# A change to a kernel

A Trainium2 kernel in Tile. Each change is traced through the code before it is run; then its result is given, and at the end why.

## The inputs

From the reference program:

~~~python
D_MODEL = 1024
BATCH = 1
SEQ = 4096
DEPTH = 1
D_MIX = D_MODEL
D_ATTN = D_MIX // 2
D_POOL = D_MIX - D_ATTN
HEAD_DIM = 64
N_Q_HEADS = D_ATTN // HEAD_DIM
N_KV_HEADS = 2
Q_PER_KV = N_Q_HEADS // N_KV_HEADS
D_KV = N_KV_HEADS * HEAD_DIM
WINDOW = 128
BLOCK = 128
N_BUCKETS = 32
MAX_DISTANCE = 128
POOL_WINDOWS = (2, 4, 8, 16)
N_POOL_GROUPS = len(POOL_WINDOWS)
POOL_GROUP = D_POOL // N_POOL_GROUPS
D_IN = 2 * D_ATTN + 2 * D_KV + 2 * D_POOL
EPS = 1e-6
NEG = -1e30
kernel_name = "hymba_bidir_swa_pool_hybrid"
_drawn_inputs = setup_inputs
def setup_inputs(seed: int = 0) -> dict:
    key = jax.random.key(seed)
    ks = jax.random.split(key, 10)
    f32 = jnp.float32
    x = jax.random.normal(ks[0], (BATCH, SEQ, D_MODEL), f32)
    pre_norm_g = 1.0 + 0.05 * jax.random.normal(ks[1], (DEPTH, D_MODEL), f32)
    w_in = jax.random.normal(ks[2], (DEPTH, D_MODEL, D_IN), f32) * D_MODEL ** -0.5
    rel_bias = 0.5 * jax.random.normal(ks[3], (N_BUCKETS, N_Q_HEADS), f32)
    attn_sink = 0.5 * jax.random.normal(ks[4], (DEPTH, N_Q_HEADS), f32)
    pool_w = jax.random.normal(ks[5], (DEPTH, N_POOL_GROUPS, POOL_GROUP, POOL_GROUP), f32) * POOL_GROUP ** -0.5
    pool_scale = 1.0 + 0.1 * jax.random.normal(ks[6], (DEPTH, D_POOL), f32)
    w_out = jax.random.normal(ks[7], (DEPTH, D_MIX, D_MODEL), f32) * D_MIX ** -0.5
    post_norm_g = 1.0 + 0.05 * jax.random.normal(ks[8], (DEPTH, D_MODEL), f32)
    return {"x": x, "pre_norm_g": pre_norm_g, "w_in": w_in, "rel_bias": rel_bias,
            "attn_sink": attn_sink, "pool_w": pool_w, "pool_scale": pool_scale,
            "w_out": w_out, "post_norm_g": post_norm_g}
def setup_inputs(seed=0):
    import zlib
    import numpy as np
    out = dict(_drawn_inputs(seed))
    spreads = {}
    factors = {'attn_sink': 8.0}
    for name, (base, spread) in spreads.items():
        noise = np.random.default_rng([zlib.crc32(name.encode()), seed]).standard_normal(out[name].shape)
        drawn = base * np.exp(spread * noise) if base else spread * noise
        out[name] = __import__('jax').numpy.asarray(drawn.astype(out[name].dtype))
    for name, factor in factors.items():
        out[name] = (out[name] * factor).astype(out[name].dtype)
    return out
~~~

## The kernel

This version passes the check below. Parts that the changes do not touch are left out, as marked.

~~~python
from contextlib import ExitStack
import numpy as np
import concourse.bass as bass
import concourse.tile as tile
from concourse import mybir
from concourse._compat import with_exitstack
F32 = mybir.dt.float32
F16 = mybir.dt.float16
BF16 = mybir.dt.bfloat16
I32 = mybir.dt.int32
AF = mybir.ActivationFunctionType
ALU = mybir.AluOpType
PSUM = bass.MemoryType.PSUM
DRAM = bass.MemoryType.DRAM
P = 128
S = 4096
D = 1024
# ... lines 18 to 20 left out
NB = S // P
# ... lines 22 to 30 left out
B_K, B_V, B_Q = 0, 1, 2
SB = 12
O11, O12, O21, O22, OT1, OT2, OT4, OT3 = range(8)
HK = KT // 2
UT = 2 * P
NU = S // UT
# ... lines 37 to 44 left out
class Steps:
# ... lines 46 to 67 left out
    def run(self):
        n_steps = len(self.steps)
        users = [[] for _ in range(n_steps)]
        open_deps = []
        for n, s in enumerate(self.steps):
# ... lines 73 to 84 left out
        while left:
            best = None
            for e, ns in waiting.items():
                if ns:
                    t = max(free[e], min(ready[n] for n in ns))
                    if best is None or t < best[0]:
# ... lines 91 to 96 left out
            _, us, _, _, _, _, dma = self.steps[n]
# ... lines 98 to 109 left out
        self.begun, self.end = begun, max(free.values())
        for n in sorted(range(n_steps), key=lambda n: (begun[n], n)):
            _, _, _, fn, args, _, _ = self.steps[n]
            fn(*args)
@with_exitstack
def hybrid_layer(ctx: ExitStack, tc, io, out):
    nc = tc.nc
    ctx.enter_context(nc.allow_low_precision("float16 pairs that carry a float32"))
    const = ctx.enter_context(tc.tile_pool(name="const", bufs=1))
    comm = ctx.enter_context(tc.tile_pool(name="comm", bufs=2))
    dram = ctx.enter_context(tc.tile_pool(name="dram", bufs=1, space=DRAM))
    gemm = ctx.enter_context(tc.tile_pool(name="gemm", bufs=1, space=PSUM))
# ... lines 122 to 136 left out
    gaf = const.tile([P, 1], F32, name="gaf")
# ... lines 138 to 152 left out
    x_scr = dram.tile([NU, P, 2, 2, HK, UT], F16, name="x_scr")
    yp_scr = dram.tile([NB, P, 4, P], F32, name="yp_scr")
    ga_scr = dram.tile([NB, P, 4, P], F32, name="ga_scr")
# ... lines 156 to 177 left out
    with ExitStack() as actx:
# ... lines 179 to 208 left out
        for q, places in ((GP, (4, 5, 6, 7, 6, 3, 20, 2)), (UU, (12, 13, 14, 15, 14, 11, 0, 10)),
                          (GA, (16, 17, 18, 19, 18, 8, 1, 9))):
            for op, i in enumerate(places):
# ... lines 212 to 243 left out
        def t_scalar(eng, out, in0, s1, op0, s2=None, op1=None):
            if op1 is None:
# ... lines 246 to 255 left out
        def square(m, i, src):
# ... lines 257 to 265 left out
        x_blk = [io["x"][b * P : (b + 1) * P, :] for b in range(NB)]
# ... lines 267 to 275 left out
        def tok(u):
            return slice(u * UT, u * UT + UT)
# ... lines 278 to 298 left out
        def gain_scale():
            m2 = comm.tile([P, 1], F32, name="m2", tag="m2")
            V.tensor_reduce(out=m2, in_=bc.pop("g"), axis=mybir.AxisListType.X, op=ALU.max)
# ... lines 302 to 314 left out
        def first_sum():
            bc["s"] = spread_tile(2, 1)
            for i in range(2):
                nc.tensor.matmul(
                    bc["s"][:, i : i + 1], xsq[:, 3, 0, i * P : (i + 1) * P], onesf[:, 0:1],
                    start=(i == 0), stop=True, skip_group_check=True,
                )
        def first_eps():
            t_scalar(V, ssq[0][:, 0:2], bc.pop("s"), EPS, ALU.add)
# ... lines 324 to 327 left out
        def spread(m, i):
            nc.tensor.matmul(
                bc[m][:, i * P : (i + 1) * P], rs4[:, i : i + 1].to_broadcast([P, P]), ident,
                start=True, stop=True, skip_group_check=True,
# ... lines 332 to 340 left out
        def norm(m, c, b, ts=slice(0, T)):
# ... lines 342 to 347 left out
        def b_out(m, c, v, u=None):
            x = xb[m % 2][:, :, :, v, c, :]
            return x.rearrange("p u b t -> p b u t") if u is None else x[:, u]
        def b_in(m, c, u=None):
            n = n_view(m, c)
            return n.rearrange("p b (u t) -> p b u t", u=2) if u is None else n[:, :, tok(u)]
# ... lines 354 to 378 left out
        do("POOL", 0.8, -3, first_root, slice(0, 2), r=["mhalf", "ssq0"], w=["rs0"])
        for i, t, k in ((2, xn1, "xn"), (3, NT[:, 2 * D : 3 * D], "ts")):
            ld(-2.5 + 0.1 * i, t, x_blk[i], 0.5, w=[k])
            do("ACT", 1.3, 14 + 0.1 * i, square, 0, i, t, w=[k, f"ssq0.{i}"])
        do("POOL", 1.0, -3, root, 0, slice(2, 4), r=["mhalf", "ssq0.2", "ssq0.3"], w=["rs1"])
# ... lines 384 to 417 left out
        def w_norm(z, group, i, n, b):
            if i == 0:
                n2_t[group] = psa.tile([P, n, P], F32, name=f"n2{group}", tag=f"n2{b}")
            for k in range(KT):
                nc.tensor.matmul(
                    n2_t[group][:, i], ones16, sqt[z][:, k * P : (k + 1) * P], start=(k == 0),
                    stop=(k == KT - 1), skip_group_check=True,
                )
        def w_scale(group, cols):
            scale_pow(sw[:, cols], n2_t.pop(group), 1e-20, W_SCALE)
# ... lines 428 to 431 left out
        def norms(keys, last, views, reads, group, cols):
            n, b = len(views), turn("n2")
            for i, (key, view, r) in enumerate(zip(keys, views, reads)):
# ... lines 435 to 438 left out
            do("DVE", 1.5, last, w_scale, group, cols, r=["gs"], w=[f"n2{b}", f"sw{group}"])
# ... lines 440 to 456 left out
        def plain_weights(q, scales, groups, keys):
            for i, op in enumerate((A11, A12, A21, A22)):
                pair(q, op, i, scales[i // 2], keys[i], groups[i // 2])
        def sum_weights(q, scale, group, key, step, eng, again=False):
# ... lines 461 to 466 left out
            if again:
                for n, op in enumerate((A11, A12, A22)):
# ... lines 469 to 479 left out
        norms([5, 5], 5, [tile_view(GP, i) for i in (0, 1)], [tile_keys(GP, i) for i in (0, 1)],
              "ga", slice(0, 2))
        norms([13, 13], 13, [tile_view(GP, i) for i in (2, 3)], [tile_keys(GP, i) for i in (2, 3)],
              "gb", slice(2, 4))
        def gp_gates():
            w_gates(cg0, slice(0, 4))
        def gp_flags():
# ... lines 487 to 491 left out
            w_gates(cg[:, 0:4], slice(0, 4))
# ... lines 493 to 495 left out
        plain_weights(GP, (sw[:, 0:1], sw[:, 2:3]), ("ga", "gb"), (9.5, 12.5, 16.0, 17.0))
        bank_t = {}
        y_n = [0]
        def bank(name, tag):
            if tag == "v":
                return psa.tile([P, 2, 2 * P], F32, name=name, tag="v")
            return gemm.tile([P, 2, 2 * P], F32, name=name, tag=f"acc{tag}")
        def mult(b, q, op, x, first, last, ks=range(HK)):
            for k in ks:
                for s in range(2):
                    for wv, xv in ((0, 0), (1, 0), (0, 1)):
                        nc.tensor.matmul(
                            b[:, s], wq[:, slot[q, op], wv, s, k, :], x[:, xv, k, :],
                            start=(first and k + s + wv + xv == 0),
                            stop=(last and k == HK - 1 and xv == 1),
                            skip_group_check=True,
                        )
        def product(bk, tag, q, op, x, first, last, ks=range(HK)):
            if first and ks[0] == 0:
                bank_t[bk] = bank(bk, tag)
            mult(bank_t[bk], q, op, x, first, last, ks)
# ... lines 517 to 524 left out
        def u_place(a, h):
            return ubuf[:, 2 * a : 2 * a + 2, 16 + h * UT : 16 + h * UT + UT]
        def s_place(a, h):
            return sg[:, 2 * a : 2 * a + 2, 8 + h * UT : 8 + h * UT + UT]
# ... lines 529 to 546 left out
        def plain(q, base):
            ops = {(0, 0): A11, (0, 1): A12, (1, 0): A21, (1, 1): A22}
            for n, (a, h) in enumerate(((0, 0), (1, 0), (0, 1), (1, 1))):
                tag = (2, "v", 0, 1)[tag_n[0] % 4]
                tag_n[0] += 1
                bk, bkey = f"plain{q}{a}{h}", f"bank{tag}"
                for kh in range(2):
                    for k in range(HK):
                        op = ops[a, kh]
                        do("PE", 0.66, base + SL * (2 * n + kh) + 0.66 * k, product, bk, tag, q, op,
# ... lines 557 to 559 left out
                if q == GP:
                    do("ACT", act(512) + 0.1, t,
                       lambda a=a, h=h, bk=bk: silu(
                           s_place(a, h), bank_t.pop(bk), a, GP, cg0),
                       r=["gates"], w=[bkey, f"sg{a}{h}"])
                elif q == UU:
                    do("ACT", act(512), t,
                       lambda a=a, h=h, bk=bk: u_scale(u_place(a, h), bank_t.pop(bk)),
                       r=extra[UU], w=[bkey, f"u{a}{h}"])
                else:
                    (i,) = ccs(1)
                    do("ACT", act(512) + 0.1, t,
                       lambda a=a, h=h, bk=bk, i=i: silu(cc[i], bank_t.pop(bk), a, GA),
# ... lines 573 to 577 left out
        def quad(m, q, g):
            base = M1 + SL * 7 * g
            y = g % 2
            Y, X, W = f"bank{y}", "bank2", "bankv"
# ... lines 582 to 585 left out
            def prod(slot, bk, tag, bkey, op, x, xk, first, last):
                for k in range(HK):
                    do("PE", SL / 4, base + SL * (slot + 0.25 * k), product, bk, tag, q, op, x,
                       first, last, range(k, k + 1),
# ... lines 590 to 597 left out
            def done(slot, bk, c, ck, bkey, a, h, final):
                def go():
                    z = bank_t.pop(bk) if final else bank_t[bk]
# ... lines 601 to 631 left out
            if q == UU:
                do("ACT", act(512), base + SL * 9 - EV,
                   lambda: A.activation(u_place(1, 0), bank_t.pop(yb), AF.Copy,
                                        scale=uf),
                   r=extra[q], w=[Y, "u10"])
            elif q == GP:
                do("ACT", act(512) + 0.1, base + SL * 9 - EV,
                   lambda: silu(s_place(1, 0), bank_t.pop(yb), 1, GP),
                   r=extra[q], w=[Y, "sg10"])
            else:
                c, ck = cc[ids[3]], f"cc{ids[3]}"
                do("ACT", act(512) + 0.1, base + SL * 9 - EV,
                   lambda: silu(c, bank_t.pop(yb), 1, GA), r=extra[q], w=[Y, ck])
# ... lines 645 to 700 left out
        norms(range(24, 28), 28, [tile_view(GA, i) for i in range(4)],
              [tile_keys(GA, i) for i in range(4)], "a4", slice(4, 8))
        def ga_flags():
            w_gates(cg[:, 4:8], slice(4, 8))
            t_scalar(V, gaf, sc[:, 4:5], GA_EVAC * H_SCALE, ALU.mult)
# ... lines 706 to 709 left out
        def u_prod(j, half):
            pp = n2_t["up", j, half] = psa.tile(
                [P, 4, P], F32, name=f"wup{j}_{half}", tag=f"wup{half}"
# ... lines 713 to 743 left out
        do("DVE", 1.5, U0 + 18, w_scale, "u4", slice(8, 12), r=["gs"], w=[f"n2{b}", "swu4", "u4"])
# ... lines 745 to 756 left out
        def prepare(m):
            key = start(m) - 55
            b = m % 2
            for i in range(4):
# ... lines 761 to 763 left out
                do("ACT", 1.3, t, square, m, i, xn, w=[k, f"ssq{m % 2}.{i}"])
            do("POOL", 1.0, key + 3, root, m, slice(0, 4), r=[f"ssq{m % 2}.{i}" for i in range(4)] + ["mhalf"],
# ... lines 766 to 786 left out
        def total_scale(name, cols):
            scale_of(sw[:, cols], n2_t.pop(name), 1e-20, W_SCALE)
            t_scalar(V, sc[:, cols], sw[:, cols], gh, ALU.mult)
            V.reciprocal(isc[:, cols], sc[:, cols])
        def wb_steps(j, key):
# ... lines 792 to 796 left out
            if j == B_V:
                norms([key], key + 2, [raw], [[rk]], f"b{j}", slice(si, si + 1))
            else:
                z, b = turn("sq"), turn("n2")
                do("ACT", act(D) + 0.2, key, total_square, z, raw, j, r=[rk], w=[f"sqt{z}", f"tot{j}"])
                do("PE", 0.1, key + 0.5, total_norm, j, slice(j, j + 1), b, r=["onesf", f"tot{j}"],
                   w=[f"n2{b}"])
                do("DVE", 1.3, key + 2, total_scale, j, slice(si, si + 1), r=["gs"],
# ... lines 805 to 858 left out
        def bias_scales():
            t_scalar(V, nsink, row_t["sk"], -1.0, ALU.mult)
            for h in range(NH):
                q = SB + B_Q + h % 4
                hs, qs, ks = slice(h, h + 1), slice(q, q + 1), slice(SB + B_K, SB + B_K + 1)
                tt(V, invc[:, hs], sc[:, qs], sc[:, ks], ALU.mult)
                tt(V, negc[:, hs], isc[:, qs], isc[:, ks], ALU.mult)
# ... lines 866 to 881 left out
        def out_sigma():
            m2 = comm.tile([P, 1], F32, name="m2", tag="m2")
            V.tensor_reduce(out=m2, in_=n2_t.pop("out"), axis=mybir.AxisListType.X, op=ALU.add)
# ... lines 885 to 888 left out
        def out_steps(key):
# ... lines 890 to 901 left out
            do("PE", 0.1, key + 33, total_norm, "out", slice(0, KT), b,
# ... lines 903 to 922 left out
        def wo_steps(k, key):
            w, v, t = RAW[:, 0], RAW[:, 1], RAW[:, 2]
            LO, HI = slice(0, 512), slice(512, D)
# ... lines 926 to 929 left out
            wo_keep(k, 0, O11, key + 2, 0)
# ... lines 931 to 934 left out
            wo_keep(k, 1, O21, key + 8, 1)
# ... lines 936 to 940 left out
            wo_keep(k, 0, OT4, key + 20, 3)
# ... lines 942 to 975 left out
    ps_s = ctx.enter_context(tc.tile_pool(name="ps_s", bufs=1, space=PSUM, reuse_waits="tile"))
    s_t = [ps_s.tile([P, 2, 512], F32, name=f"s{jj}") for jj in range(2)]
    ps_o = ctx.enter_context(tc.tile_pool(name="ps_o", bufs=1, space=PSUM, reuse_waits="tile"))
    wo = {
        o: pb1.tile([P, 2, HK, 512], F16, name=f"wo{o}")
        for o in (O11, O21, O22, OT1, OT2, OT4, OT3)
    }
    wo[O12] = wo[OT4]
    gpost = pb1.tile([P, D], F32, name="gpost")
    RK = 4 * UT
    k_all = pb1.tile([P, 2, RK], F16, name="k_all")
    q_t, v_t = {}, {}
# ... lines 988 to 992 left out
    def split(dst_h, dst_l, acc):
        nc.scalar.mul(dst_h, acc, QKV_EVAC)
        nc.vector.scalar_tensor_tensor(
            out=dst_l, in0=acc, scalar=QKV_EVAC, in1=dst_h, op0=ALU.mult, op1=ALU.subtract
        )
    def project_t(acc, j, x):
        n = 0
        for k in range(KT):
            kh, kt = divmod(k, HK)
            for w, v in ((wb_h, 0), (wb_l, 0), (wb_h, 1)):
                nc.tensor.matmul(
                    acc, w[:, j, k, :], x[:, kh, v, kt, :],
# ... lines 1005 to 1007 left out
    pt, p_t, nm_t, den_t, rd_t, pn_t = {}, {}, {}, {}, {}, {}
    def keys(b):
        return [kb for kb in range(3) if 0 <= b - 1 + kb < NB]
    plan = []
    def due(t, fn, *args):
        plan.append((t, len(plan), fn, args))
    def scores(b, half):
        u, tl = divmod(b, 2)
        tl *= P
        kbs = keys(b)
        nk = len(kbs) * P
        k0 = (b - 1 + kbs[0]) * P % RK
        cut = min(nk, RK - k0)
        segs = [(0, cut, k0)] + ([(cut, nk, 0)] if cut < nk else [])
        seen = [
            (32 * i * (kbs[0] == 0), nk - (96 - 32 * i) * (kbs[-1] == 2)) if b < NB - 2 else (0, nk)
            for i in range(4)
        ]
        for jj in range(2):
            s_ps = s_t[jj]
            for n, (qi, ki) in enumerate(((0, 0), (1, 0), (0, 1))):
                for s0, s1, kc in segs:
                    for hq, (lo, hi) in enumerate(seen):
                        c0, c1 = max(s0, lo), min(s1, hi)
                        for gg in range(2):
                            a = slice(64 * gg, 64 * gg + 64)
                            qs = slice(32 * hq, 32 * hq + 32)
                            nc.tensor.matmul(
                                s_ps[qs, gg, c0:c1],
# ... lines 1037 to 1039 left out
                                skip_group_check=True,
                            )
    def logits(b, half, i):
        kbs = keys(b)
        nk, lo, j0 = len(kbs) * P, kbs[0] * P, 2 * half
        if i == 0:
            nm_t[b, half] = pb.tile([P, 4], F32, name=f"nm{b}_{half}", tag="nm")
            den_t[b, half] = pb.tile([P, 4], F32, name=f"den{b}_{half}", tag="den")
            rd_t[b, half] = pb.tile([P, 4], F32, name=f"rd{b}_{half}", tag="rd")
            p = p_t[b, half] = pb.tile([P, 4, 3 * P + 1], F32, name=f"p{b}_{half}", tag="p")
            nc.gpsimd.tensor_copy(
                p.rearrange("p (g j) k -> p g j k", g=2)[:, :, :, nk],
                nsink.rearrange("p (g j) -> p g j", g=2)[:, :, j0 : j0 + 2],
            )
        jj, gg = divmod(i, 2)
        hh, h = 2 * gg + jj, 4 * gg + j0 + jj
        nc.vector.tensor_tensor_reduce(
            out=p_t[b, half][:, hh, :nk], in0=s_t[jj][:, gg, :nk],
            in1=bias[:, h, lo : lo + nk], scale=negc[:, h : h + 1], scalar=nsink[:, h : h + 1],
            op0=ALU.add, op1=ALU.min, accum_out=nm_t[b, half][:, hh : hh + 1],
        )
    def exps(b, half, i):
        nk = len(keys(b)) * P
        jj, gg = divmod(i, 2)
        hh = 2 * gg + jj
        p = p_t[b, half]
        nc.scalar.activation(
            p[:, hh, : nk + 1], p[:, hh, : nk + 1], AF.Exp, bias=nm_t[b, half][:, hh : hh + 1],
            scale=-1.0, accum_out=den_t[b, half][:, hh : hh + 1],
        )
    def denominators(b, half):
        den = den_t.pop((b, half))
        nc.vector.tensor_scalar(
            out=den, in0=den, scalar1=1.0 / P_SCALE, scalar2=None, op0=ALU.mult
        )
        nc.vector.reciprocal(rd_t[b, half], den)
    def prob_view(b, half):
        nk = len(keys(b)) * P
        return pn_t[b, half][:, : 8 * nk].rearrange("p (v h k) -> p v h k", v=2, h=4)
    def probs(b, half, i):
        nk = len(keys(b)) * P
        if i == 0:
            pn_t[b, half] = pb.tile(
                [P, 2 * 4 * 3 * P], F16, name=f"pn{b}_{half}", tag="pn", bufs=PN_BUFS
            )
        nc.scalar.activation(
            prob_view(b, half)[:, 0, i], p_t[b, half][:, i, :nk], AF.Copy,
            scale=rd_t[b, half][:, i : i + 1],
        )
    def rests(b, half, i):
        nk = len(keys(b)) * P
        pn4 = prob_view(b, half)
        nc.vector.scalar_tensor_tensor(
            out=pn4[:, 1, i], in0=p_t[b, half][:, i, :nk], scalar=rd_t[b, half][:, i : i + 1],
            in1=pn4[:, 0, i], op0=ALU.mult, op1=ALU.subtract,
        )
    def turn(b, half):
        kbs = keys(b)
        t = pb.tile([P, 2 * 4 * 3, P], F16, name=f"pt{b}_{half}", tag="pt", bufs=PT_BUFS)
        t4 = t[:, : 8 * len(kbs), :]
        nc.sync.dma_start(t4, pn_t[b, half][:, : 8 * len(kbs) * P], transpose=True)
        pt[b, half] = t4.rearrange("p (v g j k) q -> p v g j k q", v=2, g=2, j=2)
    def softmax(b, half, t):
        for i in range(4):
            due(t + 0.1 + 0.67 * i, logits, b, half, i)
            due(t + 0.8 + 0.8 * i, exps, b, half, i)
            due(t + 4.5 + 0.6 * i, probs, b, half, i)
            due(t + 5.1 + 0.62 * i, rests, b, half, i)
        due(t + 4.3, denominators, b, half)
        due(t + 7.8, turn, b, half)
    kv_t = {}
    def proj_k(u, i):
        kv_t[u] = gemm.tile([P, 2, UT], F32, name=f"kv{u}", tag=f"acc{i}")
        project_t(kv_t[u][:, 0], B_K, x_half(u))
    def proj_v(u):
        x = x_half(u)
        av = kv_t[u][:, 1].rearrange("p (b d) -> p b d", b=2)
        for i in range(2):
            n = 0
            for k in range(KT):
                kh, kt = divmod(k, HK)
                for v, w in ((0, wb_h), (0, wb_l), (1, wb_h)):
                    nc.tensor.matmul(
                        av[:, i], x[:, kh, v, kt, i * P : (i + 1) * P], w[:, B_V, k, :],
                        start=(n == 0), stop=(n == 3 * KT - 1),
                    )
                    n += 1
    def keep_k(u):
        ts = slice(u * UT % RK, u * UT % RK + UT)
        split(k_all[:, 0, ts], k_all[:, 1, ts], kv_t[u][:, 0])
    def keep_v(u):
# ... lines 1131 to 1138 stand in the diff
        q_t[u, half] = pb.tile([P, 2, 2, UT], F16, name=f"q{u}_{half}", tag=f"q{half}", bufs=1)
        split(q_t[u, half][:, 0], q_t[u, half][:, 1], kv_t.pop((u, half)))
    ga_t, o_t = {}, {}
# ... lines 1142 to 1169 stand in the diff
        return spare[tile][:, start : start + n]
    def spare32(tile, i):
        return spare16(tile, 2 * D * i, 2 * D).bitcast(F32)
    def high(u, name, f):
        if u:
            tag = {"12": "s1", "22": "s3"}.get(name, name)
            y = pb.tile([P, 4, 2, P], F16, name=f"y{name}_{u}", tag=f"y{tag}", bufs=1)
        else:
            n = 1024 * ("22", "12", "11", "21").index(name)
            y = spare16("l", 2048 + n, 1024).rearrange("p (k v t) -> p k v t", k=4, v=2)
        y_t[u, name] = y
        nc.scalar.copy(y[:, :, 0], f(u))
    def low(u, name, f, eng=nc.gpsimd):
        y = y_t[u, name]
        eng.tensor_tensor(out=y[:, :, 1], in0=f(u), in1=y[:, :, 0], op=ALU.subtract)
    def pair(t, u, name, f):
        due(t, high, u, name, f)
        due(t + 0.65, low, u, name, f)
    def a11(u):
        return at[2 * u + 1]
    def a21(u):
        return at[2 * u]
    def a12(u):
        return yf[u, 1]
    def a22(u):
        return yf[u, 0]
    def a_s1(u):
        return yf[u, 2]
    def pool_in(u, i):
        yf[u, i] = pb.tile([P, 4, P], F32, name=f"yf{i}_{u}", tag=f"yf{i}", bufs=1)
        nc.sync.dma_start(yf[u, i], yp_scr[2 * u + i])
    def sum1(u):
        yf[u, 2] = pb.tile([P, 4, P], F32, name=f"s1_{u}", tag="s1", bufs=1)
        nc.vector.tensor_tensor(out=yf[u, 2], in0=a21(u), in1=a22(u), op=ALU.add)
    def sum3(u):
        nc.vector.tensor_tensor(out=a21(u), in0=a21(u), in1=a11(u), op=ALU.subtract)
    def sum2(u):
        nc.vector.tensor_tensor(out=a11(u), in0=a_s1(u), in1=a11(u), op=ALU.subtract)
    def sum4(u):
        nc.gpsimd.tensor_tensor(out=a12(u), in0=a12(u), in1=a11(u), op=ALU.subtract)
    def sums(u, t):
        due(t, sum1, u)
        due(t + 0.05, sum3, u)
        due(t + 0.1, sum2, u)
        pair(t + 1.4, u, "s2", a11)
        pair(t + 10.0, u, "s3", a21)
        pair(t + 10.6, u, "s1", a_s1)
        due(t + 5.0, sum4, u)
        pair(t + 11.3, u, "s4", a12)
    LO, HI = slice(0, 512), slice(512, D)
    last_z = {}
    def last_product(i, name, o, c, first):
        if first:
            n = {(1, 0): 0, (1, 1): 2, (0, 0): 1}.get((i, c))
            last_z[i, c] = (
                gemm.tile([P, 512], F32, name=f"z{i}{c}", tag=f"acc{n}") if n is not None
                else s_t[0][:, 0]
            )
        y = y_t[0, name]
        n = 0
        for k in range(HK):
            for yi, wi in ((0, 0), (0, 1), (1, 0)):
                nc.tensor.matmul(
                    last_z[i, c], y[:, k, yi, :], wo[o][:, wi, k, :],
                    start=(first and n == 0), stop=(not first and n == 3 * HK - 1),
                    skip_group_check=True,
                )
                n += 1
    def last_gain(i, c):
        cs = (LO, HI)[c]
        nc.vector.tensor_tensor(
            out=mo_t[0][i][:, cs], in0=last_z[i, c], in1=gpost[:, cs], op=ALU.mult
        )
    def last_square(i, c):
        junk = pb.tile([P, 512], BF16, name=f"jkz{i}{c}", tag="junk", bufs=1)
        nc.scalar.activation(
            junk, last_z[i, c], AF.Square, scale=2.0**-5,
            accum_out=ss_t[0][:, 2 * i + c : 2 * i + c + 1],
        )
    def product(u, name, o, tag, acc=None):
        y = y_t.pop((u, name))
        if acc is None:
            z_t[u, tag] = gemm.tile([P, 512], F32, name=f"m{name}_{u}", tag=f"acc{tag}")
        n = 0
        for k in range(HK):
            for yi, wi in ((0, 0), (0, 1), (1, 0)):
                nc.tensor.matmul(
                    z_t[u, tag], y[:, k, yi, :], wo[o][:, wi, k, :],
                    start=(n == 0 and acc is None), stop=(n == 3 * HK - 1),
                    skip_group_check=True,
                )
                n += 1
    def open_unit(u):
        if u > 1:
            mo_t[u] = [
                pb.tile([P, D], F32, name=f"mo{u}_{i}", tag=f"mo{i}", bufs=1) for i in range(2)
            ]
        else:
            mo_t[u] = [spare32("x", 2 * u + i) for i in range(2)]
        ss_t[u] = pb.tile([P, 4], F32, name=f"ss{u}", tag="ss")
    def begin(u):
        open_unit(u)
        nc.scalar.copy(mo_t[u][0][:, HI], z_t[u, 0])
    def square(u, i, c, bank=None):
        junk = pb.tile([P, 512], BF16, name=f"jkb{u}_{i}{c}", tag="junk", bufs=1)
        src = mo_t[u][i][:, (LO, HI)[c]] if bank is None else z_t[u, bank]
        nc.scalar.activation(
            junk, src, AF.Square, scale=2.0**-5, accum_out=ss_t[u][:, 2 * i + c : 2 * i + c + 1]
        )
    def gain11(u):
        nc.vector.tensor_tensor(
            out=mo_t[u][0][:, LO], in0=z_t[u, 0], in1=gpost[:, LO], op=ALU.mult
        )
    def gain(u, i, cs, eng=nc.gpsimd):
        mo = mo_t[u][i][:, cs]
        eng.tensor_tensor(out=mo, in0=mo, in1=gpost[:, cs], op=ALU.mult)
    def add(u, dst, src, bank):
        (i, c), (k, e) = dst, src
        mo = mo_t[u]
        nc.vector.tensor_tensor(out=mo[i][:, c], in0=z_t[u, bank], in1=mo[k][:, e], op=ALU.add)
    def load_xr(u, i):
        b = 2 * u + 1 - i
        if u > 1:
            xr_t[b] = pb.tile([P, D], F32, name=f"xr{b}", tag=f"xr{i}", bufs=1)
        else:
            xr_t[b] = spare32("h", b - 1) if b else spare32("l", 0)
        nc.sync.dma_start(xr_t[b], io["x"][b * P : (b + 1) * P, :])
    def mean(u, i):
        ss = ss_t[u]
        ms = pb.tile([P, 1], F32, name=f"ms{u}_{i}", tag="ms")
        nc.vector.tensor_scalar(
            out=ms, in0=ss[:, 2 * i : 2 * i + 1], scalar1=ss[:, 2 * i + 1 : 2 * i + 2],
            scalar2=epss, op0=ALU.add, op1=ALU.add,
        )
        rs_t[u, i] = pb.tile([P, 1], F32, name=f"rs{u}_{i}", tag="rs")
        nc.gpsimd.tensor_tensor(out=rs_t[u, i], in0=ms, in1=mhalf, op=ALU.pow)
    def residual(u, i, cs):
        xr = xr_t[2 * u + 1 - i][:, cs]
        nc.vector.scalar_tensor_tensor(
            out=xr, in0=mo_t[u][i][:, cs], scalar=rs_t[u, i], in1=xr, op0=ALU.mult, op1=ALU.add
        )
    def store(u, i, cs):
        b = 2 * u + 1 - i
        nc.sync.dma_start(out[b * P : (b + 1) * P, cs], xr_t[b][:, cs])
    def load_wo(o):
        nc.sync.dma_start(wo[o], w_scr[o])
    def load_gain():
        nc.sync.dma_start(
            gpost, io["g_post"].rearrange("(o a) -> o a", o=1).to_broadcast([P, D])
        )
    now = [0.0]
    dummy = pb1.tile([P, 1], F32, name="dummy")
    def pe(us, fn, *args):
        due(now[0], fn, *args)
        now[0] += us
        return now[0]
    free = [0.0, 0.0]
    def visit(b, half):
        now[0] = max(now[0], free[0])
        t = max(pe(1.1, scores, b, half), free[1])
        softmax(b, half, t)
        free[:] = t + 2.9, t + 7.9
    def do_kv(u, i=2, late=0.0):
        pe(2.6, proj_k, u, i)
# ... lines 1334 to 1343 stand in the diff
        else:
            sums(b // 2, t + 0.7)
    M = 2.6
    def mix_p1(u):
        due(pe(M, product, u, "11", O11, 0) - 2.0, begin, u)
    def mix_p4(u):
        pe(M, product, u, "22", OT4, 2)
    def mix_p2(u):
        t = pe(M, product, u, "12", O21, 0, True)
        due(t, square, u, 0, 0, 0)
        due(t + 0.1, gain11, u)
    def mix_p6(u):
        due(pe(M, product, u, "s2", OT2, 1), add, u, (0, HI), (0, HI), 1)
    def mix_p7(u):
        t = pe(M, product, u, "s3", OT3, 0)
        due(t - 2.0, add, u, (1, HI), (0, HI), 0)
        due(t - 1.9, add, u, (1, LO), (1, HI), 2)
        due(t + 1.4, square, u, 1, 0)
        due(t + 2.0, gain, u, 1, LO)
    def mix_p5(u):
        t = pe(M, product, u, "s1", OT1, 1)
        due(t, add, u, (1, HI), (1, HI), 1)
        due(t + 0.7, square, u, 1, 1)
        due(t + 1.4, gain, u, 1, HI)
        finish(u, 1, t + 4.0)
    def mix_p3(u):
        t = pe(M, product, u, "s4", O22, 1, True)
        due(t, add, u, (0, HI), (0, HI), 1)
        due(t + 0.7, square, u, 0, 1)
        due(t + 1.4, gain, u, 0, HI)
        finish(u, 0, t + 4.0)
    def finish(u, i, t):
        due(t, mean, u, i)
        due(t + 2.0, residual, u, i, slice(0, D))
        due(t + 3.4, store, u, i, slice(0, D))
    u = NU - 1
    for o in (OT4, O11, O21, OT2):
        due(0.0, load_wo, o)
    due(0.1, load_gain)
    due(0.1, pool_in, u, 0)
    due(0.1, pool_in, u, 1)
    do_kv(u)
    due(now[0] + 1.0, lambda: nc.scalar.activation(dummy, mhalf, AF.Exp))
    do_q(u, 0)
    now[0] += 1.0
    for b in reversed(range(2, NB)):
        u = b // 2
        t0 = now[0]
        due(t0 + 10.0, load_ga, b)
        if b % 2 == 0 and 0 < b < NB - 2:
            due(t0 + 9.0, load_xr, u + 1, 1)
# ... lines 1395 to 1401 stand in the diff
            do_kv(u - 1, 2, 2.5)
            now[0] += 3.0
        elif b == NB - 3:
# ... lines 1405 to 1411 stand in the diff
            do_kv(u - 1, 1)
            mix_p2(u + 1)
            mix_p6(u + 1)
# ... lines 1415 to 1435 stand in the diff
        if b % 2 and b < NB - 1:
            due(now[0] - 1.0, pool_in, u, 0)
            due(now[0] + 2.0, pool_in, u, 1)
        if b % 2 and 1 < b < NB - 3:
            pair(t0 + 8.1, u + 1, "22", a22)
            pair(t0 + 8.7, u + 1, "12", a12)
        elif b == NB - 2:
            pair(t0 + 13.6, u, "22", a22)
            pair(t0 + 14.0, u, "12", a12)
    z = now[0]
    V, G = nc.vector, nc.gpsimd
    def at_(t, fn, *args):
        due(z + t, fn, *args)
    def soft(b, half, tl, te, td, tp, tr, tt):
        for i in range(4):
            at_(tl + 0.62 * i, logits, b, half, i)
            at_(te + 0.65 * i, exps, b, half, i)
            at_(tp + 0.55 * i, probs, b, half, i)
            at_(tr + 0.62 * i, rests, b, half, i)
        at_(td, denominators, b, half)
        at_(tt, turn, b, half)
    def cast(th, tw, u, name, f, eng):
        at_(th, high, u, name, f)
        at_(tw, low, u, name, f, eng)
    def ending(u, i, tm, tr, split=False):
        at_(tm, mean, u, i)
        for n, cs in enumerate((LO, HI) if split else (slice(0, D),)):
            at_(tr + 0.7 * n, residual, u, i, cs)
            at_(tr + 1.3 + 0.7 * n, store, u, i, cs)
    at_(0.0, scores, 1, 0)
    at_(1.1, product, 2, "s3", OT3, 0)
# ... lines 1467 to 1488 stand in the diff
    at_(53.7, last_product, 1, "21", O12, 1, False)
    soft(1, 0, 2.4, 3.1, 7.1, 7.5, 7.6, 10.3)
    soft(1, 1, 16.5, 17.2, 20.6, 21.0, 21.1, 23.6)
    soft(0, 0, 24.9, 25.6, 29.4, 29.5, 29.7, 31.7)
    soft(0, 1, 31.6, 32.3, 36.5, 36.7, 36.8, 38.8)
    at_(4.8, add, 2, (1, HI), (0, HI), 0)
    at_(5.5, add, 2, (1, LO), (1, HI), 2)
    at_(6.2, add, 2, (1, HI), (1, HI), 1)
    at_(7.0, square, 2, 1, 0)
    at_(9.9, square, 2, 1, 1)
    at_(11.5, add, 2, (0, HI), (0, HI), 1)
    at_(12.3, square, 2, 0, 1)
    at_(11.1, gain, 2, 1, LO, V)
    at_(11.8, gain, 2, 1, HI, V)
    ending(2, 1, 10.9, 12.5)
    at_(38.7, gain, 2, 0, HI, V)
    ending(2, 0, 13.8, 39.4)
    cast(5.8, 6.4, 1, "22", a22, G)
    cast(6.4, 10.2, 1, "12", a12, G)
    at_(9.0, begin, 1)
    at_(13.7, gate, 2)
    at_(14.4, sum1, 1)
    at_(15.1, sum3, 1)
    at_(15.8, sum2, 1)
# ... lines 1513 to 1520 stand in the diff
    at_(27.0, add, 1, (1, HI), (0, HI), 0)
    at_(27.7, add, 1, (1, LO), (1, HI), 2)
    at_(28.5, square, 1, 1, 0)
    at_(28.6, add, 1, (1, HI), (1, HI), 1)
    at_(31.2, square, 1, 1, 1)
    at_(36.5, add, 1, (0, HI), (0, HI), 1)
    at_(37.7, square, 1, 0, 1)
    at_(40.7, gain, 1, 1, LO, V)
    at_(41.4, gain, 1, 1, HI, V)
    ending(1, 1, 40.0, 42.1)
    at_(43.4, gain, 1, 0, HI, V)
    ending(1, 0, 40.1, 44.1)
    cast(24.7, 26.1, 0, "22", a22, G)
    cast(34.6, 35.0, 0, "12", a12, G)
    at_(33.9, gate, 1)
    cast(34.5, 35.6, 0, "11", a11, V)
    at_(45.9, gate, 0)
    cast(46.7, 47.3, 0, "21", a21, V)
    at_(30.0, open_unit, 0)
    for i, t in ((0, 48.5), (1, 53.7)):
        for c in range(2):
            at_(t + 2.6 * c - 0.09, last_square, i, c)
            at_(t + 2.6 * c - 0.05, last_gain, i, c)
        ending(0, i, t + 2.53, t + 5.0, True)
    at_(0.5, load_xr, 1, 1)
    at_(0.6, load_xr, 1, 0)
    at_(5.0, load_ga, 1)
    at_(10.4, load_xr, 0, 1)
    at_(10.5, load_xr, 0, 0)
    at_(16.0, load_ga, 0)
    at_(16.6, pool_in, 0, 0)
    at_(17.4, load_wo, O12)
    at_(27.0, pool_in, 0, 1)
    E = mybir.EngineType
    with tc.manual_schedule(engines={E.PE, E.DVE, E.Activation, E.Pool, E.SP}):
        for t, n, fn, args in sorted(plan, key=lambda s: s[:2]):
            fn(*args)
def math_sqrt(v):
    return float(v) ** 0.5
def _bucket_table():
    rel = np.arange(512) - 255
    n = np.abs(rel)
    nf = np.maximum(n, 1).astype(np.float32)
    large = 8 + (
        np.log(nf / np.float32(8)).astype(np.float32) / np.float32(np.log(16.0)) * np.float32(8)
    ).astype(np.int32)
    b = np.where(rel > 0, 16, 0) + np.where(n < 8, n, np.minimum(large, 15))
    return (np.arange(32)[:, None] == b[None, :]).astype(np.float32)
def _edge_table():
    t = np.concatenate([np.arange(8), np.arange(S - 8, S)])
    rows = []
    for w in (2, 4, 8, 16):
        left, right = w // 2, w - 1 - w // 2
        rows.append(w / (np.minimum(t + right + 1, S) - np.maximum(t - left, 0)))
    return np.asarray(rows, np.float32)
def kernel(x, pre_norm_g, w_in, rel_bias, attn_sink, pool_w, pool_scale, w_out, post_norm_g):
    import concourse.bacc as bacc
    from concourse.bass_utils import run_bass_kernel_spmd
    x2 = np.asarray(x).reshape(S, D)
    w = np.asarray(w_in).reshape(D, 2304)
    wo = np.asarray(w_out).reshape(D, D)
    def tiles(cols, n):
        return np.ascontiguousarray(cols.reshape(KT, P, n, P).transpose(2, 1, 0, 3))
    ga = w[:, 768:1280].reshape(D, 2, 4, 64).transpose(0, 2, 1, 3).reshape(D, 512)
    wq = w[:, :512].reshape(D, 2, 4, 64).transpose(0, 2, 1, 3).reshape(D, 512)
    wo_a = wo[:512].reshape(2, 4, 64, D).transpose(1, 0, 2, 3).reshape(512, D)
    key = np.arange(3 * P)[None, :] - P - np.arange(P)[:, None]
    arrays = {
        "x": np.ascontiguousarray(x2),
        "xT": np.ascontiguousarray(x2.T),
        "g_pre": np.ascontiguousarray(np.asarray(pre_norm_g).reshape(KT, P).T),
        "ident": np.eye(P, dtype=np.float32),
        "w_a": np.concatenate([tiles(w[:, 1792:2304], 4), tiles(ga, 4)], axis=0),
        "w_uT": np.ascontiguousarray(w[:, 1280:1792].T.reshape(4, P, D)),
        "w_b": tiles(np.concatenate([w[:, 512:640], w[:, 640:768], wq], axis=1), 6),
        "rel_bias": np.ascontiguousarray(np.asarray(rel_bias)),
        "sink": np.ascontiguousarray(np.asarray(attn_sink).reshape(NH)),
        "pool_w": np.ascontiguousarray(np.asarray(pool_w).reshape(4, P, P)),
        "pool_scale": np.ascontiguousarray(np.asarray(pool_scale).reshape(4, P).T),
        "w_out": np.concatenate([wo_a, wo[512:]], axis=0).reshape(KT, P, D),
# ... lines 1601 to 1617 left out
~~~

## The check

Each version is built for the chip and then run in the instruction-level simulator with its race detector on. The run must end, and the outputs must be finite and agree with the reference within bounds. A version can fail by a data race, a semaphore race, a deadlock, NaN or inf, wrong values, a read of memory that it has not written, or a refusal by the build. The simulator fills memory that was never written with NaN and refuses most reads of bytes that still belong to an earlier tile. Tile gives a tile its slot at its first write; tiles of one tag take their slots in the order in which the code first writes them, while other ready work may be reordered; a deadlock over slots is found when the kernel is built. The race detector takes semaphore waits and drains, with what follows from them, as order. Queue order serves between TensorE's matmuls and transposes, except in the row-tile case below; on another engine it does not order a compute instruction's write after an earlier compute instruction's read, whatever the distance. It also counts as data races, when nothing orders them, two engines on one PSUM bank and 32-partition quadrant, reads included; two matmuls from different row tiles of one tiling mode into one bank and quadrant; and two Pool instructions in which different Q7 cores both read or both write the same 16 partitions, the cores being counted from each operand's start partition. A wait on an engine's compute instruction covers its earlier compute instructions. Most reads of SBUF or PSUM bytes last written under another tensor's name are refused, padding included.

## Change 1, to the kernel above

~~~diff
--- before.py
+++ after.py
@@ -1131,8 +1131,8 @@
         v = pb.tile([P, 2, 2, P], F16, name=f"vv{u}", tag="v", bufs=3)
         split(v[:, 0], v[:, 1], kv_t.pop(u)[:, 1].rearrange("p (b d) -> p b d", b=2))
         v_t[u] = v
-    def proj_q(u, half):
-        kv_t[u, half] = gemm.tile([P, 2, UT], F32, name=f"aq{u}_{half}", tag=f"acc{half}")
+    def proj_q(u, half, bank):
+        kv_t[u, half] = gemm.tile([P, 2, UT], F32, name=f"aq{u}_{half}", tag=f"acc{bank}")
         for jj in range(2):
             project_t(kv_t[u, half][:, jj], B_Q + 2 * half + jj, x_half(u))
     def keep_q(u, half):
@@ -1142,28 +1142,52 @@
     def load_ga(b):
         ga_t[b] = pb.tile([P, 4, P], F32, name=f"gb{b}", tag="gb")
         nc.sync.dma_start(ga_t[b], ga_scr[b])
-    def values(b):
+    def values(b, bank):
         kbs = keys(b)
-        o_ps = o_t[b] = ps_o.tile([P, 4, P], F32, name=f"o{b}", tag="o")
-        last = 3 * len(kbs) - 1
+        if bank is None:
+            other = s_t[1][:, 0]
+        else:
+            other = gemm.tile([P, 512], F32, name=f"p{b}", tag=f"acc{bank}")
+        o_t[b] = [
+            ps_o.tile([P, 2, P], F32, name=f"o{b}", tag="o"),
+            other[:, : 2 * P].rearrange("p (j q) -> p j q", j=2),
+        ]
+        terms = ((0, 0), (1, 0), (0, 1))
+        FULL, LOW, TOP = slice(0, P), slice(0, P // 2), slice(P // 2, P)
+        def part(half, kb, ks, qs, vi, pi, start=False, stop=False):
+            ku, kt = divmod(b - 1 + kb, 2)
+            for g in range(2):
+                a = slice(64 * g, 64 * g + 64)
+                nc.tensor.matmul(
+                    o_t[b][half][a, :, qs], v_t[ku][ks, vi, kt, a],
+                    pt[b, half][ks, pi, g, :, kb - kbs[0], qs], start=start, stop=stop,
+                    skip_group_check=True,
+                )
+        def corners(half):
+            for n, (vi, pi) in enumerate(terms):
+                if 2 in kbs:
+                    part(half, 2, LOW, LOW, vi, pi, stop=(n == 2))
+                if 0 in kbs:
+                    part(1 - half, 0, TOP, TOP, vi, pi, stop=(n == 2))
         for half in range(2):
-            n = 0
-            for i, kb in enumerate(kbs):
-                ku, kt = divmod(b - 1 + kb, 2)
-                v = v_t[ku]
-                for vi, pi in ((0, 0), (1, 0), (0, 1)):
-                    for g in range(2):
-                        a = slice(64 * g, 64 * g + 64)
-                        nc.tensor.matmul(
-                            o_ps[a, 2 * half : 2 * half + 2], v[:, vi, kt, a],
-                            pt[b, half][:, pi, g, :, i, :], start=(n == 0), stop=(n == last),
-                        )
-                    n += 1
+            for n, (vi, pi) in enumerate(terms):
+                part(half, 1, FULL, FULL, vi, pi, start=(n == 0))
+        corners(0)
+        for half in range(2):
+            for kb, qs in ((0, LOW), (2, TOP)):
+                if kb in kbs:
+                    for vi, pi in terms:
+                        part(half, kb, FULL, qs, vi, pi)
+        corners(1)
     def gate(b):
         at[b] = pb.tile([P, 4, P], F32, name=f"at{b}", tag="at")
-        nc.vector.scalar_tensor_tensor(
-            out=at[b], in0=o_t.pop(b), scalar=gaf, in1=ga_t.pop(b), op0=ALU.mult, op1=ALU.mult
-        )
+        o, ga = o_t.pop(b), ga_t.pop(b)
+        for half in range(2):
+            hs = slice(2 * half, 2 * half + 2)
+            nc.vector.scalar_tensor_tensor(
+                out=at[b][:, hs], in0=o[half], scalar=gaf, in1=ga[:, hs],
+                op0=ALU.mult, op1=ALU.mult,
+            )
     at, yf, y_t, mo_t, z_t, ss_t, xr_t, rs_t = {}, {}, {}, {}, {}, {}, {}, {}
     spare = {"x": XB1, "h": XB0, "l": XT0}
     def spare16(tile, start, n):
@@ -1334,10 +1358,10 @@
         t = pe(2.8, proj_v, u)
         due(t + late, keep_k, u)
         due(t + late + 0.5, keep_v, u)
-    def do_q(u, half, late=0.0):
-        due(pe(5.3, proj_q, u, half) - half + late, keep_q, u, half)
-    def attend(b):
-        t = pe(2.1, values, b)
+    def do_q(u, half, late=0.0, bank=1):
+        due(pe(5.3, proj_q, u, half, bank) - half + late, keep_q, u, half)
+    def attend(b, bank):
+        t = pe(2.0, values, b, bank)
         due(t, gate, b)
         if b % 2:
             pair(t + 0.8, b // 2, "11", a11)
@@ -1395,7 +1419,7 @@
             due(t0 + 9.0, load_xr, u + 1, 0)
         visit(b, 0)
         if b == NB - 1:
-            do_q(u, 1, 2.8)
+            do_q(u, 1, 2.8, 0)
             due(now[0] + 0.1, load_x, u - 2)
             now[0] += 2.5
             visit(b, 1)
@@ -1405,7 +1429,7 @@
             due(free[1], load_wo, OT3)
             mix_p4(u + 1)
             mix_p1(u + 1)
-            attend(b + 1)
+            attend(b + 1, 1)
             visit(b, 1)
             due(free[1], load_wo, OT1)
             due(free[1] + 8.0, load_wo, O22)
@@ -1415,21 +1439,21 @@
         elif b % 2:
             mix_p3(u + 2)
             do_kv(u - 1)
-            attend(b + 1)
+            attend(b + 1, 0)
             visit(b, 1)
+            mix_p4(u + 1)
             mix_p1(u + 1)
-            mix_p4(u + 1)
+            mix_p6(u + 1)
             mix_p2(u + 1)
-            mix_p6(u + 1)
         else:
             do_q(u - 1, 0, 2.0 * (b == NB - 2))
             if b < NB - 2:
-                attend(b + 1)
+                attend(b + 1, 0)
             visit(b, 1)
-            do_q(u - 1, 1, 2.0 * (b == NB - 2))
+            do_q(u - 1, 1, 2.0 * (b == NB - 2), int(b < NB - 2))
             due(now[0] + 2.1, load_x, u - 3)
             if b == NB - 2:
-                attend(b + 1)
+                attend(b + 1, 1)
             elif b > 2:
                 mix_p7(u + 1)
                 mix_p5(u + 1)
@@ -1467,22 +1491,22 @@
     at_(3.7, product, 2, "s1", OT1, 1)
     at_(6.3, product, 1, "11", O11, 0)
     at_(8.9, product, 2, "s4", O22, 1, True)
-    at_(11.5, values, 2)
+    at_(11.5, values, 2, 2)
     at_(13.6, scores, 1, 1)
-    at_(14.7, product, 1, "22", OT4, 2)
-    at_(17.3, product, 1, "12", O21, 0, True)
+    at_(14.7, product, 1, "12", O21, 0, True)
+    at_(17.3, product, 1, "22", OT4, 2)
     at_(19.9, scores, 0, 0)
     at_(20.8, product, 1, "s2", OT2, 1)
     at_(23.4, product, 1, "s3", OT3, 0)
     at_(26.0, product, 1, "s1", OT1, 1)
     at_(28.6, scores, 0, 1)
     at_(29.5, last_product, 1, "22", O21, 0, True)
-    at_(32.1, values, 1)
+    at_(32.1, values, 1, 2)
     at_(34.2, product, 1, "s4", O22, 1, True)
     at_(36.8, last_product, 1, "22", O22, 1, True)
     at_(39.4, last_product, 0, "12", O21, 0, True)
     at_(42.0, last_product, 0, "12", O22, 1, True)
-    at_(44.6, values, 0)
+    at_(44.6, values, 0, None)
     at_(45.9, last_product, 0, "11", O11, 0, False)
     at_(48.5, last_product, 0, "11", O12, 1, False)
     at_(51.1, last_product, 1, "21", O11, 0, False)
@@ -1513,8 +1537,8 @@
     at_(16.55, sum4, 1)
     cast(16.6, 18.9, 1, "s2", a11, V)
     cast(18.0, 18.1, 1, "s3", a21, G)
-    at_(19.9, gain11, 1)
-    at_(20.4, square, 1, 0, 0, 0)
+    at_(17.4, gain11, 1)
+    at_(17.8, square, 1, 0, 0, 0)
     cast(23.5, 24.2, 1, "s1", a_s1, V)
     at_(23.45, add, 1, (0, HI), (0, HI), 1)
     cast(24.8, 25.0, 1, "s4", a12, G)
~~~

### Trace

1. Hunks in order.
- `proj_q`: the PSUM tag becomes `acc{bank}`.
- `values`: half 0 goes to a `ps_o` tile `[P,2,P]`, half 1 to an `acc{bank}` tile or `s_t[1][:, 0]`. Key blocks 0 and 2 are split into full-row parts and 64-row corners.
- `gate`: two DVE instructions, one per half.
- `do_q`, `attend`: take a bank.
- Main loop: banks assigned; on odd b below NB-3 the order becomes p4, p1, p6, p2.
- Tail: `values` on banks 2, 2, None; products "12" and "22" swapped; `gain11` and `square` moved earlier.

2. Does the split cover the window? `key = arange(3P) - P - q`, so for kb=0 the offset is k−128−q, inside the window when k≥q. Queries LOW take all keys; queries TOP (64..127) need keys ≥64, the TOP×TOP corner. For kb=2 the offset is k+128−q ≤128, so k≤q: queries TOP take FULL, queries LOW take keys LOW. The skipped quarters are outside the window, where the mask makes probabilities zero. `corners(0)` gives half 0 kb 2 and half 1 kb 0; `corners(1)` gives half 1 kb 2 and half 0 kb 0. Each half gets both corners once. The index `kb - kbs[0]` equals the old `i`: b=0 has kbs [1,2], indices 0,1; b=31 has kbs [0,1].

3. Accumulation flags. `start=(n == 0)` on kb=1 FULL for each g writes partitions 64g..64g+63, all 256 columns. The Trainium skill, "PSUM — Partial Sum Buffer", states that the first matmul clears bits over the bank on the written quadrants only; g=0 and g=1 use different quadrants and the halves sit in different banks. All later matmuls find bits set and add. `stop=(n == 2)` in `corners(0)` precedes further adds, but the same page gives the last flag no effect, and `skip_group_check=True` is set. Shapes: out `[64,2,64]`, moving `[64,2,64]`, stationary `[64,64]`, both operands starting at partition 0 or 64. Legal.

4. Row tiles into one bank? The corners are K=64, M=64: LOW is row tile 0, TOP is row tile 64, one tiling mode. For a middle b, PE order:
- A: FULL, both halves.
- `corners(0)`: row 0 into bank o (half 0), row 64 into `other` (half 1), alternating, three times. Different banks; no conflict inside.
- B: FULL-row parts, half 0 then half 1, 24 matmuls, mode 128×64.
- `corners(1)`: row 0 into `other`, row 64 into bank o.

So bank o receives row 0 in `corners(0)` and row 64 in `corners(1)`, on partitions 64g.. for both g: same quadrants, same mode, different row tiles. The bank `other` receives the reverse. Columns differ (LOW against TOP), which is irrelevant for a bank-level rule.

5. What orders these two groups? Only the FULL-row matmuls of B lie between, and no semaphore wait or drain is written. The check says queue order serves between TensorE instructions except across row tiles, and counts two matmuls from different row tiles "of one tiling mode". Pair by pair: corner(row 0, 64×64) to B matmul (128 rows, other mode) is not a same-mode pair, so queue order serves; B matmul to corner(row 64) likewise. The B matmul occupies all 128 rows, so it overlaps both row tiles, and it writes the same bank and quadrant as both: half 0 B parts write bank o, half 1 B parts write `other`, for both g. The chain corner → full → corner is thus ordered at each link. The statement does not spell out whether this chain is accepted for the outer pair; the mode qualifier fits a reading in which a mode change separates them. The link that closes it is `part(half, kb, FULL, qs, vi, pi)`.

6. Edges and successive calls. b=31: no kb 2; `corners(0)` row 64 into `other`, `corners(1)` row 64 into o; one row tile per bank. b=0: row 0 only. Between calls, A's FULL matmuls wait on the `gate` read, which waited on PE. `scores` into `s_t[1][:, 0]` uses rows 0..63 with M=32, another mode, and `logits` waits lie between.

7. Tag lifetimes, b=31 and 30. `do_q(u,0)` on acc1, `do_q(u,1,2.8,0)` on acc0, `do_kv(u-1,2)` acc2. b=30: `do_q(u-1,0,2.0)` acc1, kept at end+2.0; `do_q(u-1,1,..,0)` acc0; `attend(31,1)` acc1 comes after a visit and a 5.3 projection, well after `keep_q`. b=29: p4 acc2, p1 acc0 (`keep_q` at end+1.0, before `visit`/p4 finish), `attend(30,1)` acc1, gate at t, then `visit(b,1)`, `do_kv(u-1,1)` at least 1.1 later. `keep_v` is due at the end of `proj_v`; p2 follows, then p6 opens acc1. Each reader is issued before the next writer.

8. Steady even b (28): `do_q(…,0)` acc1; earlier z1 "s2" add is due at p6's end. `attend(b+1,0)` on acc0: z0 readers `square` at t and `gain11` at t+0.1 of p2; visit plus 5.3 lie between. `do_q(…,1)` acc1 after `keep_q` half 0. p7 acc0 after gate; `keep_q` half 1 at end−1; p5 opens acc1 2.6 later. Adds at t−2.0, t−1.9 read acc0, acc2, listed after the product at t−2.6.

9. Steady odd b (27): p3 accumulates onto z1 from p5; nothing takes acc1 between. `attend(b+1,0)`: acc0 last read by p7's add. p4 acc2 follows `keep_v` at end of `proj_v`. p1 acc0 follows gate. `begin` at p1 end−2.0; p6 starts at p1 end; its add reads `mo[0][HI]` after `begin`; p2 accumulates on z0 after `begin`'s read, Tile placing the wait.

10. Operand readiness in issue order. p4 now starts 1.1 after gate time t at least; y"22" comes from t0+8.1+0.65 at the latest, with visit, p3, kv and attend giving t ≥ t0+11.1. p6 starts ≥ t+6.3; "s2" low is at t+0.7+1.4+0.65 = t+2.75. Tags: y"12" shares `ys1`, popped by p2 before "s1" high at t+11.3? p2 starts ≥ t+8.9, yes. y"22" shares `ys3`, read before t+10.7.

11. Tail. `values 2` on acc2 at 11.5 follows the add at 5.5; gate 13.7; "22" on acc2 at 17.3. "12" at 14.7 follows `begin` 9.0 and low 10.2; `gain11` 17.4 and `square` 17.8 precede "s3" at 23.4. "22" read at 17.3 precedes "s3" high at 18.0 on `ys3`. `load_wo O12` at 17.4 overwrites `wo[OT4]` after the product at 17.3; by 0.1 it stays behind. `values 1` on acc2 at 32.1 follows add 27.7; gate 33.9; `last_product (1,1)` on acc2 at 36.8. `values 0` on `s_t[1]` at 44.6 follows `logits` at 31.6–33.5; `last_z[0,1]` uses `s_t[0]`.

12. `gate`: one PSUM input each, at partition 0; `at` slices disjoint. PSUM count unchanged: acc tags are 2 KiB, `o` pads to one bank.

13. Weighing. Arithmetic, flags and tag lifetimes close. The riskiest new access is the row-64 corner into bank o after the row-0 corner; the FULL-row parts between them order it by a chain of different-mode links. If that chain were not accepted the failure would be a data race. A pass is the forecast.

Verdict before the run: it passes the check (chance of passing: 66 in 100).

### Result

The version failed with a data race.

~~~text
PsumBankConflict: PSUM bank conflict (core 0): PE WRITE(p30_6780) and the earlier PE WRITE(p30_6780) both use PSUM bank 2, partitions 0-31, and nothing orders them: the earlier instruction is PE instruction #9808 and engine PE is only synchronized with PE instructions through #9618. PSUM collision: two Tensor Engine matmuls from different row tiles (stationary operands at SBUF partitions 64 and 0, tiling mode 64x64) write the same PSUM bank quadrant (partitions 0-63 and 0-63) without ordering. The PE array runs different row tiles of one tiling mode concurrently; on trn2 this is NRT error 1004 (PSUM_COLLISION) at 4 or more fp32 columns per matmul and silently wrong sums at 1-2 columns.
Prior Instruction I-6804 :  PE Matmult out=[dt.float32@p30_6780_set+64:[[512, 64], [128, 2], [1, 64]]] in=[dt.float16@pt30_1_6748_set+198208:[[3072, 64], [384, 2], [1, 64]], dt.float16@vv14_6381_set+32896:[[512, 64], [1, 64]]] start_tensor_calc=False stop_tensor_calc=True tile_size=(64, 64) tile_position=(64, 0) ldweights=False 
Current Instruction I-6830 :  PE Matmult out=[dt.float32@p30_6780_set:[[512, 64], [128, 2], [1, 64]]] in=[dt.float16@pt30_1_6748_set+256:[[3072, 64], [384, 2], [1, 64]], dt.float16@vv15_6096_set+128:[[512, 64], [1, 64]]] start_tensor_calc=False stop_tensor_calc=False tile_size=(64, 64) tile_position=(0, 0) ldweights=False 
~~~

## Trying a fix

The message names two 64x64 matmuls into `p30`, the half 1 bank of `values(30)`. The prior one reads `vv14` from partition 64: the TOP corner of key block 0, third term, issued by `corners(0)`. The current one reads `vv15` from partition 0: the LOW corner of key block 2, issued by `corners(1)`. PE is only synchronized through #9618, before #9808, so for the race detector the full-row matmuls between them order nothing. The change's split of banks by `half` sets this off, and the `o` bank meets the same pair in reverse. Each bank needs one row tile only. The row-0 corner always serves queries LOW and the row-64 corner queries TOP, so splitting the banks by query side keeps both corners. `start` must then be set only by half 0, because both halves share each bank.

~~~diff
--- before.py
+++ after.py
@@ -1150,6 +1150,6 @@
             other = gemm.tile([P, 512], F32, name=f"p{b}", tag=f"acc{bank}")
         o_t[b] = [
-            ps_o.tile([P, 2, P], F32, name=f"o{b}", tag="o"),
-            other[:, : 2 * P].rearrange("p (j q) -> p j q", j=2),
+            ps_o.tile([P, 4, P // 2], F32, name=f"o{b}", tag="o"),
+            other[:, : 2 * P].rearrange("p (j q) -> p j q", j=4),
         ]
         terms = ((0, 0), (1, 0), (0, 1))
@@ -1157,8 +1157,9 @@
         def part(half, kb, ks, qs, vi, pi, start=False, stop=False):
             ku, kt = divmod(b - 1 + kb, 2)
+            side = int(qs.start > 0)
             for g in range(2):
                 a = slice(64 * g, 64 * g + 64)
                 nc.tensor.matmul(
-                    o_t[b][half][a, :, qs], v_t[ku][ks, vi, kt, a],
+                    o_t[b][side][a, 2 * half : 2 * half + 2], v_t[ku][ks, vi, kt, a],
                     pt[b, half][ks, pi, g, :, kb - kbs[0], qs], start=start, stop=stop,
                     skip_group_check=True,
@@ -1172,5 +1173,6 @@
         for half in range(2):
             for n, (vi, pi) in enumerate(terms):
-                part(half, 1, FULL, FULL, vi, pi, start=(n == 0))
+                for qs in (LOW, TOP):
+                    part(half, 1, FULL, qs, vi, pi, start=(half == 0 and n == 0))
         corners(0)
         for half in range(2):
@@ -1178,13 +1180,13 @@
                 if kb in kbs:
                     for vi, pi in terms:
-                        part(half, kb, FULL, qs, vi, pi)
+                        part(half, kb, FULL, qs, vi, pi, stop=(pi == 1))
         corners(1)
     def gate(b):
         at[b] = pb.tile([P, 4, P], F32, name=f"at{b}", tag="at")
         o, ga = o_t.pop(b), ga_t.pop(b)
-        for half in range(2):
-            hs = slice(2 * half, 2 * half + 2)
+        for side in range(2):
+            qs = slice(side * P // 2, (side + 1) * P // 2)
             nc.vector.scalar_tensor_tensor(
-                out=at[b][:, hs], in0=o[half], scalar=gaf, in1=ga[:, hs],
+                out=at[b][:, :, qs], in0=o[side], scalar=gaf, in1=ga[:, :, qs],
                 op0=ALU.mult, op1=ALU.mult,
             )
~~~

Every 64-row corner into the `o` bank now sits on row tile 0, and every one into `other` on row tile 64, in all calls. Half 0's first matmul clears the bits of each bank and quadrant; half 1 then overwrites clear columns, as `mult` does for its second slice. Four heads of 64 queries still fill 256 columns. The new risks are the stepped `gate` views and a later fault in the change's bank assignments or tail order that this race hid. Chance of passing: 80 in 100.

The patched version passed the check.

The pass confirms that one row tile per bank closes the race for the detector (not run on a chip). The patch cures the fault and adds no wait. Paired corners still write different banks. It gives up the full-width key block 1 matmuls: 12 per `values` call become 24 of half the columns. Start placement, the added stops and the stepped `gate` views passed together; none was tested alone.

## Why change 1 failed

The rule comes from the check and the message: two matmuls from different row tiles of one tiling mode into one bank and quadrant need a wait or drain between them. Queue order does not count, and different columns do not help. Before the change, `values` had only full-row matmuls, so no bank saw two row tiles of one mode there.

The Trainium skill, "PSUM — Partial Sum Buffer", reports error 1004 for such writes when concurrent; whether the 24 full-row matmuls between them keep them apart on a chip was not run.

The trace in hindsight. Step 4 found the exact pair: "same quadrants, same mode, different row tiles". Step 5 then dismissed it: "The chain corner → full → corner is thus ordered at each link." It assumed that queue order through the full-row matmuls carries over to the outer pair, while admitting that the check did not say so. The check withdraws queue order across row tiles; only waits and drains remain, and step 5 itself noted that none is written. `part(half, kb, FULL, qs, vi, pi)` is neither. Step 13 rested the pass on that link and should have forecast a data race at b=30.

Steps 7 and 9 place `keep_v` at the end of `proj_v`, but `due(t + late + 0.5, keep_v, u)` puts it at least 0.5 later; the next writer of that bank still comes after it, so their conclusions stand.

To carry over. When a change introduces matmuls on part of the array rows, list for each PSUM bank and quadrant the row tiles of one tiling mode that write it. Two different ones need a semaphore wait or a drain between them, or separate banks or quadrants; full-row matmuls queued between them do not order them for the race detector.
